# A change to a kernel

A Trainium2 kernel in Tile for eight cores. Each change is traced through the code before it is run; then its result is given, and at the end why.

## The reference

~~~python
import jax, jax.numpy as jnp
from jax import lax
import numpy as np
D_MODEL = 2048
BATCH = 1
SEQ = 256
DEPTH = 1
D_MIX = D_MODEL
D_CONF = D_MIX // 2
D_SC = D_MIX - D_CONF
CONF_KERNEL = 31
SC_KERNEL = 3
D_IN_PROJ = 2 * D_CONF + 3 * D_SC
PEER_HEADS = 8
N_KEYS = 128
N_EXPERTS = N_KEYS * N_KEYS
D_KEY = 256
D_HALF = D_KEY // 2
TOPK_HALF = 16
TOPK = 16
TOKEN_BLOCK = 128
LN_EPS = 1e-5
DEEPNORM_ALPHA = (2.0 * DEPTH) ** 0.25
DEEPNORM_BETA = (8.0 * DEPTH) ** -0.25
kernel_name = 'hybrid_conformer_shortconv_peer_layer'
def layer_norm(x, g, b):
    xf = x.astype(jnp.float32)
    mu = jnp.mean(xf, axis=-1, keepdims=True)
    var = jnp.mean(jnp.square(xf - mu), axis=-1, keepdims=True)
    y = (xf - mu) * lax.rsqrt(var + LN_EPS) * g.astype(jnp.float32) + b.astype(jnp.float32)
    return y.astype(x.dtype)
def causal_depthwise_conv(x, w, b):
    k, c = w.shape
    y = lax.conv_general_dilated(
        x, w[:, None, :].astype(x.dtype), window_strides=(1,), padding=[(k - 1, 0)],
        dimension_numbers=('NWC', 'WIO', 'NWC'), feature_group_count=c)
    return y + b
def peer_block(x_tok, w_q, sub_keys, peer_u, peer_v):
    t = x_tok.shape[0]
    q = (x_tok @ w_q).reshape(t, PEER_HEADS, 2, D_HALF)
    s = jnp.einsum('thpc,hpnc->thpn', q, sub_keys).astype(jnp.float32)
    s1, i1 = lax.top_k(s[:, :, 0], TOPK_HALF)
    s2, i2 = lax.top_k(s[:, :, 1], TOPK_HALF)
    cand = (s1[..., :, None] + s2[..., None, :]).reshape(t, PEER_HEADS, TOPK_HALF * TOPK_HALF)
    top_s, ci = lax.top_k(cand, TOPK)
    e1 = jnp.take_along_axis(i1, ci // TOPK_HALF, axis=-1)
    e2 = jnp.take_along_axis(i2, ci % TOPK_HALF, axis=-1)
    experts = e1 * N_KEYS + e2
    g = jax.nn.softmax(top_s, axis=-1)
    u_sel = peer_u[experts]
    act = jax.nn.gelu(jnp.einsum('td,thkd->thk', x_tok, u_sel), approximate=False)
    coef = act * g.astype(act.dtype)
    v_sel = peer_v[experts]
    return jnp.einsum('thk,thkd->td', coef, v_sel)
def setup_float32(seed: int = 0) -> dict:
    key = jax.random.key(0)
    ks = jax.random.split(key, 20)
    f32 = jnp.float32
    L = DEPTH
    def nrm(k, shape, scale):
        return jax.random.normal(k, shape, f32) * scale
    return {
        'x': jax.random.normal(ks[0], (BATCH, SEQ, D_MODEL), f32),
        'w_in': nrm(ks[1], (L, D_MODEL, D_IN_PROJ), D_MODEL ** -0.5),
        'b_in': nrm(ks[2], (L, D_IN_PROJ), 0.02),
        'conf_conv_w': nrm(ks[3], (L, CONF_KERNEL, D_CONF), CONF_KERNEL ** -0.5),
        'conf_conv_b': nrm(ks[4], (L, D_CONF), 0.02),
        'conf_ln_g': 1.0 + nrm(ks[5], (L, D_CONF), 0.02),
        'conf_ln_b': nrm(ks[6], (L, D_CONF), 0.02),
        'sc_conv_w': nrm(ks[7], (L, SC_KERNEL, D_SC), SC_KERNEL ** -0.5),
        'sc_conv_b': nrm(ks[8], (L, D_SC), 0.02),
        'w_out': nrm(ks[9], (L, D_MIX, D_MODEL), D_MIX ** -0.5 * DEEPNORM_BETA),
        'b_out': nrm(ks[10], (L, D_MODEL), 0.02),
        'ln1_g': 1.0 + nrm(ks[11], (L, D_MODEL), 0.02),
        'ln1_b': nrm(ks[12], (L, D_MODEL), 0.02),
        'w_q': nrm(ks[13], (L, D_MODEL, PEER_HEADS * D_KEY), D_MODEL ** -0.5),
        'sub_keys': nrm(ks[14], (L, PEER_HEADS, 2, N_KEYS, D_HALF), D_HALF ** -0.5),
        'peer_u': nrm(ks[15], (L, N_EXPERTS, D_MODEL), D_MODEL ** -0.5),
        'peer_v': nrm(ks[16], (L, N_EXPERTS, D_MODEL), DEEPNORM_BETA),
        'ln2_g': 1.0 + nrm(ks[17], (L, D_MODEL), 0.02),
        'ln2_b': nrm(ks[18], (L, D_MODEL), 0.02),
    }
def reference_float32(x, w_in, b_in, conf_conv_w, conf_conv_b, conf_ln_g, conf_ln_b,
              sc_conv_w, sc_conv_b, w_out, b_out, ln1_g, ln1_b,
              w_q, sub_keys, peer_u, peer_v, ln2_g, ln2_b):
    splits = [D_CONF, 2 * D_CONF, 2 * D_CONF + D_SC, 2 * D_CONF + 2 * D_SC]
    for l in range(DEPTH):
        h = x @ w_in[l] + b_in[l]
        a_val, a_gate, sc_b, sc_c, sc_h = jnp.split(h, splits, axis=-1)
        a = a_val * jax.nn.sigmoid(a_gate)
        a = causal_depthwise_conv(a, conf_conv_w[l], conf_conv_b[l])
        a = jax.nn.silu(layer_norm(a, conf_ln_g[l], conf_ln_b[l]))
        s = sc_b * causal_depthwise_conv(sc_c * sc_h, sc_conv_w[l], sc_conv_b[l])
        y = jnp.concatenate([a, s], axis=-1) @ w_out[l] + b_out[l]
        x = layer_norm(DEEPNORM_ALPHA * x + y, ln1_g[l], ln1_b[l])
        x_blocks = x.reshape(-1, TOKEN_BLOCK, D_MODEL)
        wq_l, sk_l, u_l, v_l = w_q[l], sub_keys[l], peer_u[l], peer_v[l]
        f = lax.map(lambda xb: peer_block(xb, wq_l, sk_l, u_l, v_l), x_blocks)
        f = f.reshape(x.shape)
        x = layer_norm(DEEPNORM_ALPHA * x + f, ln2_g[l], ln2_b[l])
    return x
_drawn_inputs = setup_float32
def setup_float32(seed=0):
    import zlib
    import numpy as np
    out = dict(_drawn_inputs(seed))
    spreads = {}
    factors = {'conf_ln_g': 2.901, 'conf_ln_b': 3.508, 'sc_conv_b': 2.734, 'ln2_g': 2.826, 'ln2_b': 2.842}
    for name, (base, spread) in spreads.items():
        noise = np.random.default_rng([zlib.crc32(name.encode()), seed]).standard_normal(out[name].shape)
        drawn = base * np.exp(spread * noise) if base else spread * noise
        out[name] = __import__('jax').numpy.asarray(drawn.astype(out[name].dtype))
    for name, factor in factors.items():
        out[name] = (out[name] * factor).astype(out[name].dtype)
    return out
def setup_inputs():
    return {k: jnp.asarray(v).astype(jnp.bfloat16) for k, v in setup_float32(0).items()}
def reference(**inputs):
    out = reference_float32(**{k: v.astype(jnp.float32) for k, v in inputs.items()})
    return jax.tree.map(lambda v: v.astype(jnp.bfloat16), out)
~~~

## The kernel

This version passes the check below. Lines that stand in the diff are not repeated here, as marked.

~~~python
import numpy as np
import ml_dtypes
import concourse.bass as bass
import concourse.tile as tile
from concourse import mybir
BF = mybir.dt.bfloat16
F16 = mybir.dt.float16
F32 = mybir.dt.float32
U32 = mybir.dt.uint32
AF = mybir.ActivationFunctionType
OP = mybir.AluOpType
AX = mybir.AxisListType
GROUPS = [list(range(8))]
ALL = ("core_a", "core_b", "hbm")
ALPHA = 2.0 ** 0.25
EPS = 1e-5
NEG = -3.0e38
def input_shard_spec():
    return {
        "conf_conv_w": (None, None, ALL),
        "conf_conv_b": (None, ALL),
        "sc_conv_w": (None, None, ALL),
        "sc_conv_b": (None, ALL),
        "w_out": (None, None, ALL),
        "b_out": (None, ALL),
        "w_q": (None, None, ALL),
        "sub_keys": (None, ALL, None, None, None),
        "peer_u": (None, ALL, None),
        "peer_v": (None, ALL, None),
    }
def _constants():
# ... lines 32 to 45 stand in the diff
    out = outs[0]
    pid = nc.partition_id()
    pidv = nc.vector.partition_id()
    const_d = nc.inline_tensor(_constants())
    E = mybir.EngineType
    from contextlib import ExitStack
# ... lines 52 to 57 stand in the diff
        st.enter_context(tc.manual_schedule(engines={E.PE, E.Activation, E.DVE, E.SP, E.Pool}))
        def gate(dma, trigger):
            tc.add_manual_dep(dma.ins, trigger.ins.name, mybir.DependencyInfo(mybir.DependencyClass.Sync, mybir.DependencyReason.DATA), reason="send first")
        cst = per.tile([128, 256], BF, name="cst")
        selm = per.tile([128, 1152], BF, name="selm")
        identb = cst[:, 0:128]
        iota = cst[:, 128:256]
# ... lines 65 to 71 stand in the diff
        vecbT = per.tile([128, 48], F32, name="vecbT")
        keysT = per.tile([128, 2, 128], BF, name="keysT")
        r_mine = per.tile([128, 520], F16, name="r_mine")
# ... lines 75 to 82 stand in the diff
        ph1 = p1.__enter__()
        x_sb = ph1.tile([128, 2, 2048], BF, name="x_sb")
        xT = ph1.tile([128, 16, 256], BF, name="xT")
        win = ph1.tile([128, 5, 16, 128], BF, name="win")
        wout = ph1.tile([128, 16, 256], BF, name="wout")
        wq = ph1.tile([128, 16, 256], BF, name="wq")
        diag = ph1.tile([128, 34, 128], BF, name="diag")
        glu = ph1.tile([128, 288], F16, name="glu")
        scp = ph1.tile([128, 258], F16, name="scp")
        sg = ph1.tile([128, 256], F32, name="sg")
        cc_sb = ph1.tile([128, 256], F32, name="cc_sb")
        cs_sb = ph1.tile([128, 256], F32, name="cs_sb")
        sq = ph1.tile([128, 2, 256], BF, name="sq")
        a_mine = ph1.tile([128, 264], F16, name="a_mine")
        s_mine = ph1.tile([128, 256], F16, name="s_mine")
        a_all = ph1.tile([128, 8, 264], F16, name="a_all")
        s_all = ph1.tile([128, 8, 256], F16, name="s_all")
        a_n = ph1.tile([128, 8, 256], F16, name="a_n")
        yT = ph1.tile([128, 8, 256], F16, name="yT")
        keys = ph1.tile([128, 2, 128], BF, name="keys")
        r_all = ph1.tile([128, 8, 520], F16, name="r_all")
        xres = ph1.tile([128, 2, 256], F32, name="xres")
        dum = per.tile([128, 8], F32, name="dum")
        x = ins["x"]
# ... lines 107 to 113 stand in the diff
        nc.vector.memset(vec[:], 0.0)
        nc.vector.memset(vecb[:], 0.0)
        nc.vector.memset(dum[:], 0.0)
        nc.scalar.dma_start(out=cst[:], in_=const_d[:, 0:256])
# ... lines 118 to 134 stand in the diff
        nc.gpsimd.dma_start(out=vecb[32:48, :], in_=ins["ln1_b"][0].rearrange("(a c) -> a c", c=128))
        nc.gpsimd.dma_start(out=keys[:], in_=ins["sub_keys"][0, 0].rearrange("h n c -> n h c"))
        nc.scalar.activation(dum[:, 0:1], dum[:, 1:2], AF.Sigmoid)
        nc.vector.tensor_copy(ident16[:], identb)
        nc.vector.memset(ones16[:], 1.0)
        mhalf = per.tile([128, 2], F32, name="mhalf")
        nc.vector.memset(mhalf[:], -0.5)
        nc.vector.memset(glu[:, 0:30], 0.0)
        nc.vector.memset(scp[:, 0:2], 0.0)
        def x_transpose(tt, h):
            pt = pst.tile([128, 8, 128], BF, name="pt")
            for k in range(8):
                nc.tensor.transpose(pt[:, k], x_sb[:, tt, (h * 8 + k) * 128:(h * 8 + k + 1) * 128], identb)
            dst = xT[:, h * 8:(h + 1) * 8, tt * 128:(tt + 1) * 128]
            if h == 0:
                nc.vector.tensor_copy(dst, pt[:])
            else:
                nc.scalar.copy(dst, pt[:])
        x_transpose(0, 0)
        x_transpose(0, 1)
        x_transpose(1, 0)
        x_transpose(1, 1)
        pv = pst.tile([128, 128], BF, name="pt")
        nc.tensor.transpose(pv[:], vec[:], identb)
        nc.vector.tensor_copy(vecT[:], pv[:, 0:48])
        def col(i):
            return vecT[:, i:i + 1]
# ... lines 162 to 168 stand in the diff
                hp[s] = psm.tile([128, 256], F32, name="mm")
            for k in range(lo, hi):
                nc.tensor.matmul(hp[s][:], lhsT=win[:, s, k, :], rhs=xT[:, k, :], start=(k == 0), stop=(k == 15))
        in_proj(1)
        nc.scalar.activation(sg[:], hp[1][:], AF.Sigmoid, bias=col(1))
        in_proj(0)
        nc.vector.scalar_tensor_tensor(glu[:, 30:286], hp[0][:], col(0), sg[:], OP.add, OP.mult)
        nc.scalar.activation(dum[:, 0:1], dum[:, 1:2], AF.Silu)
        pv2 = pst.tile([128, 128], BF, name="pt")
        nc.tensor.transpose(pv2[:], vecb[:], identb)
        nc.vector.tensor_copy(vecbT[:], pv2[:, 0:48])
        pk = pst.tile([128, 2, 128], BF, name="pt")
        for h in range(2):
            nc.tensor.transpose(pk[:, h], keys[:, h], identb)
        nc.vector.tensor_copy(keysT[:], pk[:])
        for k in range(3):
            nc.vector.tensor_scalar(diag[:, 31 + k], identb, col(37 + k), None, OP.mult)
        pc = psm.tile([128, 256], F32, name="mm")
        for k in range(31):
            nc.tensor.matmul(pc[:], lhsT=diag[:, k], rhs=glu[:, k:k + 256], start=(k == 0), stop=(k == 30))
        nc.scalar.activation(sq[:, 0], pc[:], AF.Square, bias=col(36))
        nc.vector.tensor_scalar(a_mine[:, 0:256], pc[:], col(36), None, OP.add)
        def send_stats(dst, v_list, q_list, n):
            ps = psm.tile([128, 4], F32, name="mm")
            m = len(v_list)
            for tt in range(2):
                for o, lst in ((0, v_list), (2, q_list)):
                    for j in range(m):
                        nc.tensor.matmul(ps[:, o + tt:o + tt + 1], lhsT=lst[j][:, tt * 128:(tt + 1) * 128], rhs=ones16[:, 0:1], start=(j == 0), stop=(j == m - 1))
            d32 = dst.bitcast(F32)
            nc.vector.tensor_scalar(d32[:, 0:2], ps[:, 0:2], 1.0 / n, None, OP.mult)
            nc.scalar.activation(d32[:, 2:4], ps[:, 2:4], AF.Copy, bias=EPS / 8, scale=1.0 / n)
        in_proj(3, 0, 4)
        send_stats(a_mine[:, 256:264], [a_mine[:, 0:256]], [sq[:, 0]], 1024)
        def bcast(cc, i, dst, src):
            return cc.remote_dma_broadcast_einops(dst[:].bitcast(U32), src[:].bitcast(U32), remote_sem=cc.sems[i], repeat="R p f -> S p R f")
# ... lines 205 to 211 stand in the diff
            nc.vector.scalar_tensor_tensor(scp[:, 2:258], hp[4][:], col(4), cc_sb[:], OP.add, OP.mult)
            for j in range(2):
                nc.vector.tensor_scalar(
                    xres[:, j], xT[:, bass.ds(pidv * 2 + j, 1), :].rearrange("p a t -> p (a t)"), ALPHA, col(41 + j), OP.mult, OP.add
                )
            in_proj(2)
            pc2 = psm.tile([128, 256], F32, name="mm")
            for k in range(3):
                nc.tensor.matmul(pc2[:], lhsT=diag[:, 31 + k], rhs=scp[:, k:k + 256], start=(k == 0), stop=(k == 2))
            nc.scalar.activation(cs_sb[:], pc2[:], AF.Identity, bias=col(40))
            nc.vector.scalar_tensor_tensor(s_mine[:], hp[2][:], col(2), cs_sb[:], OP.add, OP.mult)
            inc_s = bcast(cc, 1, s_all, s_mine)
# ... lines 224 to 244 stand in the diff
                    nc.scalar.copy(dst, pt[:])
        def ln_rows(every, off, slot, base):
            t = tiny[:, base:base + 16]
            nc.vector.tensor_reduce(t[:, 0:4], every[:, :, off:off + 8].bitcast(F32).rearrange("p r s -> p s r"), AX.X, OP.add)
            for tt in range(2):
                nc.vector.scalar_tensor_tensor(t[:, 4 + tt:5 + tt], t[:, tt:tt + 1], t[:, tt:tt + 1], t[:, 2 + tt:3 + tt], OP.mult, OP.subtract)
            nc.vector.tensor_scalar(t[:, 4:6], t[:, 4:6], -1.0, EPS, OP.mult, OP.max)
            nc.gpsimd.tensor_tensor(t[:, 8:10], t[:, 4:6], mhalf[:], OP.pow)
            dg = per.tile([128, 4, 128], F16, name="dg")
            nc.vector.tensor_tensor(t[:, 10:12], t[:, 0:2], t[:, 8:10], OP.mult)
            for j in range(2):
                nc.vector.tensor_scalar(dg[:, j], ident16[:], t[:, 8 + j:9 + j], None, OP.mult)
            psa = psm.tile([128, 256], F32, name="mm")
            nc.tensor.matmul(psa[:], lhsT=ones16[:], rhs=dg[:, 0:2].rearrange("p a b -> p (a b)"), start=True, stop=True)
            nc.scalar.copy(lnb[:, slot, :], psa[:])
            for j in range(2, 4):
                nc.vector.tensor_scalar(dg[:, j], ident16[:], t[:, 8 + j:9 + j], None, OP.mult)
            psb = psm.tile([128, 256], F32, name="mm")
            nc.tensor.matmul(psb[:], lhsT=ones16[:], rhs=dg[:, 2:4].rearrange("p a b -> p (a b)"), start=True, stop=True)
            nc.scalar.copy(lnb[:, slot + 1, :], psb[:])
        ln_rows(a_all, 256, 0, 0)
        po = [psm.tile([128, 256], F32, name="mm") for _ in range(2)]
# ... lines 267 to 273 stand in the diff
            nc.vector.tensor_tensor(a_n[:, s8], a_n[:, s8], lnb[:, 1:2, :].to_broadcast([128, 2, 256]), OP.subtract)
            if hh % 2 == 0:
                for j in range(hh * 2, hh * 2 + 2):
                    nc.scalar.activation(yT[:, j], a_n[:, j], AF.Silu, bias=colb(8 + j), scale=colb(j))
            else:
                for j in range(hh * 2, hh * 2 + 2):
                    nc.vector.tensor_scalar(a_n[:, j], a_n[:, j], colb(j), colb(8 + j), OP.mult, OP.add)
                nc.scalar.activation(yT[:, s8], a_n[:, s8], AF.Silu)
            for k in range(hh * 2, hh * 2 + 2):
                for j in range(2):
                    nc.tensor.matmul(po[j][:], lhsT=wout[:, k, j * 128:(j + 1) * 128], rhs=yT[:, k, :], start=False, stop=(k == 7))
# ... lines 285 to 292 stand in the diff
            cc.wait_inc(cc.sems[0], inc, acquire=[r_all[:]])
        gate(load_u(1), trig_r)
        for et in range(2, 5):
            load_u(et)
        ln_rows(r_all, 512, 2, 16)
        transpose_u(1, "aa")
        pq2 = [psm.tile([128, 256], F32, name="mm") for _ in range(2)]
        pA = [psm.tile([128, 256], F32, name="mm") for _ in range(2)]
        for R in range(8):
            v = x1T[:, 2 * R:2 * R + 2]
# ... lines 303 to 323 stand in the diff
            load_u(et)
        for j in range(2):
            nc.scalar.activation(gel[:, j], pA[j][:], AF.Gelu)
        pss = psm.tile([128, 4, 128], F32, name="mm")
# ... lines 328 to 334 stand in the diff
        cand = p2.tile([128, 2, 256], F32, name="cand")
# ... lines 336 to 365 stand in the diff
                top[:, 2 * tt + 1, :].unsqueeze(1).to_broadcast([128, 16, 16]),
# ... lines 367 to 525 stand in the diff
~~~

## The check

Each version is built for the chip and then run in the instruction-level simulator with its race detector on. The run must end, and the outputs must be finite and agree with the reference within bounds. A version can fail by a data race, a semaphore race, a deadlock, NaN or inf, wrong values, a read of memory that it has not written, or a refusal by the build. The simulator fills memory that was never written with NaN and refuses most reads of bytes that still belong to an earlier tile. Tile gives a tile its slot at its first write; tiles of one tag take their slots in the order in which the code first writes them, while other ready work may be reordered; a deadlock over slots is found when the kernel is built.

## Change 1, to the kernel above

~~~diff
--- before.py
+++ after.py
@@ -32,14 +32,10 @@
     c = np.zeros((128, 128 * 11), np.float32)
     c[:, 0:128] = np.eye(128)
     c[:, 128:256] = np.arange(128)[None, :]
-    for ch in range(4):
-        for tt in range(2):
-            base = 256 + (ch * 2 + tt) * 128
-            for r in range(8):
-                for a in range(16):
-                    c[r * 16 + a, base + ch * 32 + tt * 16 + a] = 1.0
     p = np.arange(128)
-    c[:, 1280:1408] = 0.25 * ((p[:, None] % 32) == (p[None, :] % 32))
+    for g in range(8):
+        c[p, 256 + g * 128 + g * 16 + p % 16] = 1.0
+    c[:, 1280:1408] = 0.125 * ((p[:, None] % 16) == (p[None, :] % 16))
     return c.astype(ml_dtypes.bfloat16)
 def kernel(tc, ins, outs):
     nc = tc.nc
@@ -52,6 +48,7 @@
     with ExitStack() as st:
         per = st.enter_context(tc.sbuf_pool(name="per", bufs=1))
         ust = st.enter_context(tc.sbuf_pool(name="ust", bufs=5))
+        utp = st.enter_context(tc.sbuf_pool(name="utp", bufs=16))
         pst = st.enter_context(tc.psum_pool(name="pst", bufs=2))
         psm = st.enter_context(tc.psum_pool(name="psm", bufs=5))
         psf = st.enter_context(tc.psum_pool(name="psf", bufs=1))
@@ -65,7 +62,6 @@
         ident16 = per.tile([128, 128], F16, name="ident16")
         ones16 = per.tile([128, 128], F16, name="ones16")
         comb = per.tile([128, 128], F32, name="comb")
-        UT = per.tile([128, 16, 2048], BF, name="UT")
         vec = per.tile([128, 128], BF, name="vec")
         vecb = per.tile([128, 128], BF, name="vecb")
         vecT = per.tile([128, 48], F32, name="vecT")
@@ -75,8 +71,8 @@
         x1T = per.tile([128, 16, 256], F16, name="x1T")
         lnb = per.tile([128, 4, 256], F16, name="lnb")
         tiny = per.tile([128, 96], F32, name="tiny")
-        g2 = per.tile([128, 512], BF, name="g2")
-        b2 = per.tile([128, 512], BF, name="b2")
+        g2 = per.tile([128, 256], BF, name="g2")
+        b2 = per.tile([128, 256], BF, name="b2")
         qT = per.tile([128, 2, 256], F16, name="qT")
         s_sb = per.tile([128, 4, 128], F32, name="s_sb")
         p1 = tc.sbuf_pool(name="p1", bufs=1)
@@ -107,7 +103,8 @@
         w_in = ins["w_in"]
         win_v = w_in[0].rearrange("(k p) (s c) -> p s k c", p=128, s=5)
         peer_u = ins["peer_u"][0].rearrange("(e p) d -> e p d", p=128)
-        peer_v = ins["peer_v"][0].rearrange("(e p) d -> p e d", p=128)
+        peer_v = ins["peer_v"][0].rearrange("(e p) d -> e p d", p=128)
+        w_out_v = ins["w_out"][0].rearrange("(k p) c -> p k c", p=128)
         b_in = ins["b_in"][0].rearrange("(s c) -> s c", s=5)
         def load_win(s, lo, hi):
             return nc.sync.dma_start(out=win[:, s, lo:hi], in_=win_v[:, s, lo:hi, bass.ds(pid * 128, 128)])
@@ -118,17 +115,18 @@
         for tt in range(2):
             nc.sync.dma_start(out=x_sb[:, tt, :], in_=x[0, tt * 128:(tt + 1) * 128, :])
         nc.scalar.dma_start(out=vec[5:36, :], in_=ins["conf_conv_w"][0])
-        nc.gpsimd.dma_start(out=vec[36:37, :], in_=ins["conf_conv_b"][:, :])
-        nc.gpsimd.dma_start(out=vec[0:5, :], in_=b_in[:, bass.ds(pid * 128, 128)])
+        nc.scalar.dma_start(out=vec[36:37, :], in_=ins["conf_conv_b"][:, :])
         nc.gpsimd.dma_start(out=vec[37:40, :], in_=ins["sc_conv_w"][0])
         nc.gpsimd.dma_start(out=vec[40:41, :], in_=ins["sc_conv_b"][:, :])
         nc.gpsimd.dma_start(out=vec[41:43, :], in_=ins["b_out"][0].rearrange("(a c) -> a c", c=128))
+        nc.gpsimd.dma_start(out=vec[0:5, :], in_=b_in[:, bass.ds(pid * 128, 128)])
         load_win(1, 0, 8)
         load_win(1, 8, 16)
         load_win(0, 0, 8)
         load_win(0, 8, 16)
         load_win(3, 0, 16)
         load_win(4, 0, 16)
+        load_win(2, 0, 16)
         nc.gpsimd.dma_start(out=vecb[0:8, :], in_=ins["conf_ln_g"][0].rearrange("(a c) -> a c", c=128))
         nc.gpsimd.dma_start(out=vecb[8:16, :], in_=ins["conf_ln_b"][0].rearrange("(a c) -> a c", c=128))
         nc.gpsimd.dma_start(out=vecb[16:32, :], in_=ins["ln1_g"][0].rearrange("(a c) -> a c", c=128))
@@ -162,7 +160,10 @@
         def colb(i):
             return vecbT[:, i:i + 1]
         for k in range(31):
-            nc.vector.tensor_scalar(diag[:, k], identb, col(5 + k), None, OP.mult)
+            if k < 26:
+                nc.vector.tensor_scalar(diag[:, k], identb, col(5 + k), None, OP.mult)
+            else:
+                nc.scalar.activation(diag[:, k], identb, AF.Copy, scale=col(5 + k))
         hp = {}
         def in_proj(s, lo=0, hi=16):
             if lo == 0:
@@ -205,7 +206,8 @@
         with tc.collective(replica_groups=GROUPS, shared_outs=[a_all[:], s_all[:]], sems=2) as cc:
             inc_a = bcast(cc, 0, a_all, a_mine)
             trig_a = cc.last_trigger
-            gate(load_win(2, 0, 16), trig_a)
+            gate(nc.sync.dma_start(out=wout[:, 8:16], in_=w_out_v[:, 8:16]), trig_a)
+            nc.sync.dma_start(out=wout[:, 0:8], in_=w_out_v[:, 0:8])
             in_proj(3, 4, 16)
             nc.scalar.activation(cc_sb[:], hp[3][:], AF.Identity, bias=col(3))
             in_proj(4)
@@ -224,21 +226,20 @@
             trig_s = cc.last_trigger
             cc.wait_inc(cc.sems[0], inc_a, acquire=[a_all[:]])
             cc.wait_inc(cc.sems[1], inc_s, acquire=[s_all[:]])
-        d = nc.sync.dma_start(out=wout[:, 8:16], in_=ins["w_out"][0].rearrange("(k p) c -> p k c", p=128)[:, 8:16])
-        gate(d, trig_s)
-        nc.sync.dma_start(out=wout[:, 0:8], in_=ins["w_out"][0].rearrange("(k p) c -> p k c", p=128)[:, 0:8])
         un = {}
         def load_u(et):
             un[et] = ust.tile([128, 2048], BF, name="un")
             return nc.sync.dma_start(out=un[et][:], in_=peer_u[et])
-        load_u(0)
+        gate(load_u(0), trig_s)
         nc.sync.dma_start(out=wq[:], in_=ins["w_q"][0].rearrange("(k p) c -> p k c", p=128))
+        UT = {}
         def transpose_u(et, engines):
+            UT[et] = utp.tile([128, 16, 128], BF, name="ut")
             for h in range(2):
                 pt = pst.tile([128, 8, 128], BF, name="pt")
                 for k in range(8):
                     nc.tensor.transpose(pt[:, k], un[et][:, (h * 8 + k) * 128:(h * 8 + k + 1) * 128], identb)
-                dst = UT[:, h * 8:(h + 1) * 8, et * 128:(et + 1) * 128]
+                dst = UT[et][:, h * 8:(h + 1) * 8, :]
                 if engines[h] == "v":
                     nc.vector.tensor_copy(dst, pt[:])
                 else:
@@ -267,7 +268,7 @@
         for j in range(2):
             for k in range(8):
                 nc.tensor.matmul(po[j][:], lhsT=wout[:, 8 + k, j * 128:(j + 1) * 128], rhs=s_all[:, k, :], start=(k == 0), stop=False)
-        transpose_u(0, "vv")
+        transpose_u(0, "aa")
         for hh in range(4):
             s8 = slice(hh * 2, hh * 2 + 2)
             nc.vector.tensor_tensor(a_n[:, s8], a_all[:, s8, 0:256], lnb[:, 0:1, :].to_broadcast([128, 2, 256]), OP.mult)
@@ -285,8 +286,8 @@
         for j in range(2):
             nc.vector.tensor_tensor(r_mine[:, j * 256:(j + 1) * 256], po[j][:], xres[:, j], OP.add)
             nc.scalar.activation(sq[:, j], r_mine[:, j * 256:(j + 1) * 256], AF.Square)
+        send_stats(r_mine[:, 512:520], [r_mine[:, 0:256], r_mine[:, 256:512]], [sq[:, 0], sq[:, 1]], 2048)
         nc.scalar.activation(dum[:, 0:1], dum[:, 1:2], AF.Gelu)
-        send_stats(r_mine[:, 512:520], [r_mine[:, 0:256], r_mine[:, 256:512]], [sq[:, 0], sq[:, 1]], 2048)
         with tc.collective(replica_groups=GROUPS, shared_outs=[r_all[:]], sems=1) as cc:
             inc = bcast(cc, 0, r_all, r_mine)
             trig_r = cc.last_trigger
@@ -303,21 +304,23 @@
             rv = r_all[:, R, 0:512].rearrange("p (j t) -> p j t", j=2)
             nc.vector.tensor_tensor(v, rv, lnb[:, 2:3, :].to_broadcast([128, 2, 256]), OP.mult)
             nc.vector.tensor_tensor(v, v, lnb[:, 3:4, :].to_broadcast([128, 2, 256]), OP.subtract)
-            k = 2 * R
-            nc.vector.tensor_scalar(x1T[:, k], x1T[:, k], colb(16 + k), colb(32 + k), OP.mult, OP.add)
-            k = 2 * R + 1
-            nc.scalar.activation(x1T[:, k], x1T[:, k], AF.Identity, bias=colb(32 + k), scale=colb(16 + k))
+            for k in (2 * R, 2 * R + 1):
+                if k % 4 == 0:
+                    nc.vector.tensor_scalar(x1T[:, k], x1T[:, k], colb(16 + k), colb(32 + k), OP.mult, OP.add)
+                else:
+                    nc.scalar.activation(x1T[:, k], x1T[:, k], AF.Identity, bias=colb(32 + k), scale=colb(16 + k))
             for k in (2 * R, 2 * R + 1):
                 for j in range(2):
                     nc.tensor.matmul(pq2[j][:], lhsT=wq[:, k, j * 128:(j + 1) * 128], rhs=x1T[:, k, :], start=(k == 0), stop=(k == 15))
                 for j in range(2):
-                    nc.tensor.matmul(pA[j][:], lhsT=UT[:, k, j * 128:(j + 1) * 128], rhs=x1T[:, k, :], start=(k == 0), stop=(k == 15))
+                    nc.tensor.matmul(pA[j][:], lhsT=UT[j][:, k], rhs=x1T[:, k, :], start=(k == 0), stop=(k == 15))
         nc.vector.tensor_copy(qT[:, 0], pq2[0][:])
         nc.scalar.copy(qT[:, 1], pq2[1][:])
         p1.__exit__(None, None, None)
         p2 = st.enter_context(tc.sbuf_pool(name="p2", bufs=1, reuse_waits="tile"))
         p2r = st.enter_context(tc.sbuf_pool(name="p2r", bufs=3, reuse_waits="tile"))
-        vst = st.enter_context(tc.sbuf_pool(name="vst", bufs=5, reuse_waits="tile"))
+        ohp = st.enter_context(tc.sbuf_pool(name="ohp", bufs=9, reuse_waits="tile"))
+        vst = st.enter_context(tc.sbuf_pool(name="vst", bufs=9, reuse_waits="tile"))
         gel = p2.tile([128, 16, 256], F16, name="gel")
         transpose_u(2, "aa")
         for et in range(5, 8):
@@ -328,7 +331,8 @@
         for tt in range(2):
             for j in range(2):
                 nc.tensor.matmul(pss[:, tt * 2 + j], lhsT=qT[:, j, tt * 128:(tt + 1) * 128], rhs=keysT[:, j], start=True, stop=True)
-        nc.vector.tensor_copy(s_sb[:], pss[:])
+        nc.vector.tensor_copy(s_sb[:, 0:2], pss[:, 0:2])
+        nc.scalar.copy(s_sb[:, 2:4], pss[:, 2:4])
         top = p2.tile([128, 4, 16], F32, name="top")
         idx = p2.tile([128, 4, 16], U32, name="idx")
         rep = p2.tile([128, 4, 128], F32, name="rep")
@@ -336,30 +340,26 @@
         crep = p2.tile([128, 2, 256], F32, name="crep")
         ctop = p2.tile([128, 2, 16], F32, name="ctop")
         cidx = p2.tile([128, 2, 16], U32, name="cidx")
+        ge = p2.tile([128, 2, 16], F32, name="ge")
+        sel = [p2.tile([128, 48], F16, name=f"sel{t}") for t in range(2)]
+        selr = [p2.tile([16, 8, 48], F16, name=f"selr{t}") for t in range(2)]
+        selc = p2.tile([16, 2, 3, 128], F16, name="selc")
+        selT = [p2.tile([128, 3, 16], F32, name=f"selT{t}") for t in range(2)]
+        ab = p2.tile([128, 2, 2, 16], U32, name="ab")
+        abf = p2.tile([128, 2, 2, 16], F16, name="abf")
+        idf = p2.tile([128, 4, 16], F16, name="idf")
+        oh = p2.tile([128, 2, 16, 16], F16, name="oh")
+        gsend = [p2.tile([128, 8, 16, 16], F16, name=f"gsend{t}") for t in range(2)]
+        grecv = [p2.tile([128, 8, 16, 16], F16, name=f"grecv{t}") for t in range(2)]
         def top16(vals, tv, ti, scratch):
             nc.vector.max(tv[:, 0:8], vals)
             nc.vector.max_index(ti[:, 0:8], tv[:, 0:8], vals)
             nc.vector.match_replace(scratch, tv[:, 0:8], vals, NEG)
             nc.vector.max(tv[:, 8:16], scratch)
             nc.vector.max_index(ti[:, 8:16], tv[:, 8:16], scratch)
-        def experts(et):
-            ps = psm.tile([128, 256], F32, name="mm")
-            for k in range(16):
-                nc.tensor.matmul(ps[:], lhsT=UT[:, k, et * 128:(et + 1) * 128], rhs=x1T[:, k, :], start=(k == 0), stop=(k == 15))
-            nc.scalar.activation(gel[:, et], ps[:], AF.Gelu)
-        vts = {}
-        def load_v(c, h):
-            vts[c, h] = vst.tile([128, 8, 512], BF, name="vt")
-            return nc.sync.dma_start(out=vts[c, h][:], in_=peer_v[:, h * 8:(h + 1) * 8, c * 512:(c + 1) * 512])
-        def step(et):
-            if et + 1 < 16:
-                transpose_u(et + 1, "aa")
-                if et + 6 < 16:
-                    load_u(et + 6)
-            experts(et)
-        for n in range(4):
-            top16(s_sb[:, n], top[:, n], idx[:, n], rep[:, n])
-        for tt in range(2):
+        def topk(tt):
+            for n in (2 * tt, 2 * tt + 1):
+                top16(s_sb[:, n], top[:, n], idx[:, n], rep[:, n])
             nc.vector.tensor_tensor(
                 cand[:, tt].rearrange("p (a b) -> p a b", a=16),
                 top[:, 2 * tt, :].unsqueeze(2).to_broadcast([128, 16, 16]),
@@ -367,159 +367,188 @@
                 OP.add,
             )
             top16(cand[:, tt], ctop[:, tt], cidx[:, tt], crep[:, tt])
-        nm = tiny[:, 32:34]
-        se = tiny[:, 34:36]
-        ge = p2.tile([128, 2, 16], F32, name="ge")
-        nc.vector.tensor_scalar(nm, ctop[:, :, 0], -1.0, None, OP.mult)
-        sel = p2.tile([128, 2, 48], F16, name="sel")
-        ab = p2.tile([128, 2, 2, 16], U32, name="ab")
-        nc.vector.tensor_scalar(ab[:, :, 0], cidx[:], 4, None, OP.logical_shift_right)
-        nc.vector.tensor_scalar(ab[:, :, 1], cidx[:], 15, None, OP.bitwise_and)
-        abf = p2.tile([128, 4, 16], F16, name="abf")
-        nc.vector.tensor_copy(abf[:], ab[:].rearrange("p t h k -> p (t h) k"))
-        idf = p2.tile([128, 4, 16], F16, name="idf")
-        nc.vector.tensor_copy(idf[:], idx[:])
-        oh = p2.tile([128, 4, 16, 16], F16, name="oh")
-        nc.vector.tensor_tensor(
-            oh[:].rearrange("p n k s -> p (n k) s"), abf[:].rearrange("p n k -> p (n k)").unsqueeze(2).to_broadcast([128, 64, 16]),
-            iota[:, 0:16].unsqueeze(1).to_broadcast([128, 64, 16]), OP.is_equal)
-        nc.vector.tensor_tensor(oh[:], oh[:], idf[:].unsqueeze(2).to_broadcast([128, 4, 16, 16]), OP.mult)
-        with nc.allow_low_precision(reason="exact small integers"):
-            nc.vector.tensor_reduce(sel[:, :, 0:32], oh[:].rearrange("p (t h) k s -> p t (h k) s", t=2), AX.X, OP.add)
-        for et in range(2, 6):
-            step(et)
-        for tt in range(2):
-            nc.scalar.activation(ge[:, tt], ctop[:, tt], AF.Exp, bias=nm[:, tt:tt + 1], accum_out=se[:, tt:tt + 1])
-        nc.vector.reciprocal(se, se)
-        for tt in range(2):
-            nc.vector.tensor_scalar(sel[:, tt, 32:48], ge[:, tt], se[:, tt:tt + 1], None, OP.mult)
-        selr = p2.tile([16, 8, 2, 48], F16, name="selr")
-        with tc.collective(replica_groups=GROUPS, shared_outs=[selr[:]], sems=1) as cc:
-            inc = cc.remote_dma_broadcast_einops(selr[:], sel[:], remote_sem=cc.sems[0], rearrange="R (S a) t c -> S a R t c")
-            cc.wait_inc(cc.sems[0], inc, acquire=[selr[:]])
-        step(6)
-        step(7)
-        xo = p2.tile([128, 16, 32], F16, name="xo")
-        for tt in range(2):
-            nc.vector.tensor_copy(xo[:, :, tt * 16:(tt + 1) * 16], x1T[:, :, bass.ds(pidv * 16 + tt * 128, 16)])
-        pr = psf.tile([128, 512], F32, name="pr")
-        for k in range(16):
-            c, b = k // 4, k % 4
-            nc.tensor.matmul(pr[c * 32:(c + 1) * 32, b * 128:(b + 1) * 128], lhsT=xo[:, k], rhs=ident16[:], start=True, stop=True,
-                             skip_group_check=True)
-        zres = p2.tile([128, 512], F32, name="zres")
-        nc.vector.tensor_scalar(zres[:], pr[:], ALPHA, None, OP.mult)
-        step(8)
-        selc = p2.tile([16, 2, 3, 128], F16, name="selc")
-        for tt in range(2):
-            nc.vector.tensor_copy(selc[:, tt].rearrange("p c (r k) -> p c r k", r=8), selr[:, :, tt, :].rearrange("p r (c k) -> p c r k", c=3))
-        pq = pst.tile([128, 3, 2, 16], F16, name="pt")
-        for tt in range(2):
+            nm = tiny[:, 32 + tt:33 + tt]
+            se = tiny[:, 34 + tt:35 + tt]
+            nc.vector.tensor_scalar(nm, ctop[:, tt, 0:1], -1.0, None, OP.mult)
+            nc.scalar.activation(ge[:, tt], ctop[:, tt], AF.Exp, bias=nm, accum_out=se)
+            nc.vector.tensor_scalar(ab[:, tt, 0], cidx[:, tt], 4, None, OP.logical_shift_right)
+            nc.vector.tensor_scalar(ab[:, tt, 1], cidx[:, tt], 15, None, OP.bitwise_and)
+            nc.vector.tensor_copy(abf[:, tt], ab[:, tt])
+            nc.vector.tensor_copy(idf[:, 2 * tt:2 * tt + 2], idx[:, 2 * tt:2 * tt + 2])
+            nc.vector.tensor_tensor(
+                oh[:].rearrange("p n k s -> p (n k) s"), abf[:, tt].rearrange("p n k -> p (n k)").unsqueeze(2).to_broadcast([128, 32, 16]),
+                iota[:, 0:16].unsqueeze(1).to_broadcast([128, 32, 16]), OP.is_equal)
+            nc.vector.tensor_tensor(oh[:], oh[:], idf[:, 2 * tt:2 * tt + 2].unsqueeze(2).to_broadcast([128, 2, 16, 16]), OP.mult)
+            with nc.allow_low_precision(reason="exact small integers"):
+                nc.vector.tensor_reduce(sel[tt][:, 0:32], oh[:].rearrange("p n k s -> p (n k) s"), AX.X, OP.add)
+            nc.vector.reciprocal(se, se)
+            nc.vector.tensor_scalar(sel[tt][:, 32:48], ge[:, tt], se, None, OP.mult)
+            with tc.collective(replica_groups=GROUPS, shared_outs=[selr[tt][:]], sems=1) as cc:
+                inc = cc.remote_dma_broadcast_einops(selr[tt][:], sel[tt][:], remote_sem=cc.sems[0], rearrange="R (S a) c -> S a R c")
+                cc.wait_inc(cc.sems[0], inc, acquire=[selr[tt][:]])
+        last = {}
+        def experts(et):
+            ps = psm.tile([128, 256], F32, name="mm")
+            for k in range(16):
+                nc.tensor.matmul(ps[:], lhsT=UT[et][:, k], rhs=x1T[:, k, :], start=(k == 0), stop=(k == 15))
+            last[et] = nc.scalar.activation(gel[:, et], ps[:], AF.Gelu)
+        vts = {}
+        def load_v(et, after):
+            if et < 9:
+                vts[et] = vst.tile([128, 2048], BF, name="vt")
+            else:
+                vts[et] = utp.tile([128, 2048], BF, name="vt2", tag="ut")
+            gate(nc.sync.dma_start(out=vts[et][:], in_=peer_v[et]), last[after])
+        def step(et):
+            if et + 1 < 16:
+                transpose_u(et + 1, "aa")
+                if et + 6 < 16:
+                    load_u(et + 6)
+            experts(et)
+            if 3 <= et < 15:
+                load_v(et - 3, et - 1)
+        def selections(tt):
+            nc.vector.tensor_copy(selc[:, tt].rearrange("p c (r k) -> p c r k", r=8), selr[tt][:].rearrange("p r (c k) -> p c r k", c=3))
+            pq = pst.tile([128, 3, 16], F16, name="pt")
             for c in range(3):
-                nc.tensor.transpose(pq[:, c, tt], selc[:, tt, c], ident16[0:16, 0:16])
-        selT = p2.tile([128, 3, 32], F32, name="selT")
-        nc.vector.tensor_copy(selT[:], pq[:].rearrange("p c t a -> p c (t a)"))
-        gsend = p2.tile([128, 8, 16, 32], F16, name="gsend", tag="gx")
-        grecv = p2.tile([128, 8, 16, 32], F16, name="grecv")
-        ohp = st.enter_context(tc.sbuf_pool(name="ohp", bufs=9, reuse_waits="tile"))
-        def group(q4):
+                nc.tensor.transpose(pq[:, c], selc[:, tt, c], ident16[0:16, 0:16])
+            nc.vector.tensor_copy(selT[tt][:], pq[:])
+        def onehots(tt, q4):
             ps = psm.tile([128, 4, 128], F32, name="mm")
             for u in range(4):
                 t = q4 * 4 + u
                 e1 = ohp.tile([128, 128], F16, name="e1")
                 e2 = ohp.tile([128, 128], F16, name="e2")
-                nc.vector.tensor_scalar(e1[:], iota, selT[:, 0, t:t + 1], None, OP.is_equal)
-                nc.vector.tensor_scalar(e2[:], iota, selT[:, 1, t:t + 1], selT[:, 2, t:t + 1], OP.is_equal, OP.mult)
+                nc.vector.tensor_scalar(e1[:], iota, selT[tt][:, 0, t:t + 1], None, OP.is_equal)
+                nc.vector.tensor_scalar(e2[:], iota, selT[tt][:, 1, t:t + 1], selT[tt][:, 2, t:t + 1], OP.is_equal, OP.mult)
                 nc.tensor.matmul(ps[:, u], lhsT=e2[:], rhs=e1[:], start=True, stop=True)
             nc.scalar.copy(
-                gsend[:, :, :, q4 * 4:(q4 + 1) * 4].rearrange("p s i t -> p (s i) t"),
+                gsend[tt][:, :, :, q4 * 4:(q4 + 1) * 4].rearrange("p s i t -> p (s i) t"),
                 ps[:].rearrange("p t i -> p i t"))
+        def g_exchange(tt):
+            with tc.collective(replica_groups=GROUPS, shared_outs=[grecv[tt][:]], sems=1) as cc:
+                inc = cc.remote_dma_broadcast_einops(
+                    grecv[tt][:].rearrange("p r i t -> p r (i t)"), gsend[tt][:].rearrange("p r i t -> p r (i t)"),
+                    remote_sem=cc.sems[0], rearrange="R p S f -> S p R f")
+                cc.wait_inc(cc.sems[0], inc, acquire=[grecv[tt][:]])
+        coef = gel
+        def coefs(tt, lo, hi):
+            for et in range(lo, hi):
+                v = coef[:, et, tt * 128:(tt + 1) * 128].rearrange("p (r a) -> p r a", r=8)
+                nc.vector.tensor_tensor(v, v, grecv[tt][:, :, et, :], OP.mult)
+        topk(0)
+        step(2)
+        step(3)
+        step(4)
+        topk(1)
+        step(5)
+        selections(0)
+        step(6)
+        onehots(0, 0)
+        step(7)
+        selections(1)
+        onehots(0, 1)
+        onehots(0, 2)
+        step(8)
+        onehots(0, 3)
+        g_exchange(0)
+        onehots(1, 0)
         step(9)
-        for q4 in range(4):
-            group(q4)
-            if q4 % 2 == 1:
-                step(10 + q4 // 2)
-        for q4 in range(4, 8):
-            group(q4)
-            if q4 % 2 == 1:
-                step(10 + q4 // 2)
-        for c in range(4):
-            for h in range(2):
-                load_v(c, h) if c * 2 + h < 5 else None
-        with tc.collective(replica_groups=GROUPS, shared_outs=[grecv[:]], sems=1) as cc:
-            inc = cc.remote_dma_broadcast_einops(
-                grecv[:].rearrange("p r i t -> p r (i t)"), gsend[:].rearrange("p r i t -> p r (i t)"),
-                remote_sem=cc.sems[0], rearrange="R p S f -> S p R f")
-            cc.wait_inc(cc.sems[0], inc, acquire=[grecv[:]])
+        onehots(1, 1)
+        onehots(1, 2)
+        step(10)
+        onehots(1, 3)
+        g_exchange(1)
+        xz = []
+        for tt in range(2):
+            z0 = p2.tile([128, 2176], F16, name=f"xz{tt}")
+            nc.gpsimd.memset(z0[:], 0.0)
+            nc.vector.tensor_scalar(
+                z0[:].rearrange("p (c x) -> p c x", x=272)[:, :, 0:256].rearrange("p c (b y) -> p c b y", y=128)[:, :, :, 0:16],
+                x1T[:, :, bass.ds(pidv * 16 + tt * 128, 16)].rearrange("p (c b) a -> p c b a", b=2), ALPHA, None, OP.mult)
+            xz.append(z0)
+        nc.gpsimd.dma_start(out=selm[:], in_=const_d[:, 256:1408])
+        for c in range(8):
+            sl = slice(c * 16, (c + 1) * 16)
+            nc.gpsimd.dma_start(out=g2[sl, :], in_=ins["ln2_g"][0:1, c * 256:(c + 1) * 256].to_broadcast([16, 256]))
+            nc.gpsimd.dma_start(out=b2[sl, :], in_=ins["ln2_b"][0:1, c * 256:(c + 1) * 256].to_broadcast([16, 256]))
+        step(11)
+        step(12)
+        step(13)
+        coefs(0, 0, 13)
         step(14)
         step(15)
-        coef = gel
-        for et in range(16):
-            nc.vector.tensor_tensor(
-                coef[:, et].rearrange("p (t r a) -> p t r a", t=2, r=8),
-                gel[:, et].rearrange("p (t r a) -> p t r a", t=2, r=8),
-                grecv[:, :, et, :].rearrange("p r (t a) -> p t r a", t=2), OP.mult)
-        nc.gpsimd.dma_start(out=selm[:], in_=const_d[:, 256:1408])
-        for c in range(4):
-            sl = slice(c * 32, (c + 1) * 32)
-            nc.gpsimd.dma_start(out=g2[sl, :], in_=ins["ln2_g"][0:1, c * 512:(c + 1) * 512].to_broadcast([32, 512]))
-            nc.gpsimd.dma_start(out=b2[sl, :], in_=ins["ln2_b"][0:1, c * 512:(c + 1) * 512].to_broadcast([32, 512]))
-        pf = psf.tile([128, 512], F32, name="pr")
-        n = 0
-        pend = []
-        def collect():
-            m, fr = pend.pop(0)
-            nc.tensor.matmul(pf[:], lhsT=selm[:, m * 128:(m + 1) * 128], rhs=fr[:], start=(m == 0), stop=(m == 7))
-        for c in range(4):
-            for tt in range(2):
-                ps = psm.tile([128, 512], F32, name="mm")
-                for et in range(16):
-                    nc.tensor.matmul(ps[:], lhsT=coef[:, et, tt * 128:(tt + 1) * 128], rhs=vts[c, et // 8][:, et % 8], start=(et == 0), stop=(et == 15))
-                if tt == 1:
-                    for h in range(2):
-                        i = c * 2 + 5 + h
-                        if i < 8:
-                            load_v(i // 2, i % 2)
-                if pend:
-                    collect()
-                fs = p2r.tile([128, 512], F16, name="fs")
-                fr = p2r.tile([128, 512], F16, name="fr")
-                nc.scalar.copy(fs[:], ps[:])
-                with tc.collective(replica_groups=GROUPS, shared_outs=[fr[:]], sems=1) as cc:
-                    inc = cc.remote_dma_broadcast_einops(fr[:], fs[:], remote_sem=cc.sems[0], rearrange="R (S a) f -> S (R a) f")
-                    cc.wait_inc(cc.sems[0], inc, acquire=[fr[:]])
-                pend.append((n, fr))
-                n += 1
+        for et in range(12, 16):
+            load_v(et, et - 1)
+        coefs(0, 13, 16)
+        coefs(1, 0, 16)
+        pfs = {}
+        def residual(tt):
+            pfs[tt] = psf.tile([128, 256], F32, name="pr")
+            for b in range(2):
+                for c2 in range(8):
+                    nc.tensor.matmul(pfs[tt][:, b * 128:(b + 1) * 128], lhsT=xz[tt][:, (2 * c2 + b) * 128:(2 * c2 + b + 1) * 128], rhs=ident16[:],
+                                     start=(c2 == 0), stop=False, skip_group_check=True)
+        frs = {}
+        def second(tt, c):
+            ps = psm.tile([128, 512], F32, name="mm")
+            for et in range(16):
+                nc.tensor.matmul(ps[:], lhsT=coef[:, et, tt * 128:(tt + 1) * 128], rhs=vts[et][:, c * 512:(c + 1) * 512], start=(et == 0), stop=(et == 15))
+            fs = p2r.tile([128, 512], F16, name="fs")
+            fr = p2r.tile([128, 512], F16, name="fr")
+            nc.scalar.copy(fs[:], ps[:])
+            with tc.collective(replica_groups=GROUPS, shared_outs=[fr[:]], sems=1) as cc:
+                inc = cc.remote_dma_broadcast_einops(fr[:], fs[:], remote_sem=cc.sems[0], rearrange="R (S a) f -> S (R a) f")
+                cc.wait_inc(cc.sems[0], inc, acquire=[fr[:]])
+            frs[tt, c] = fr
+        def collect(tt, c):
+            for h in range(2):
+                g = 2 * c + h
+                nc.tensor.matmul(pfs[tt][:], lhsT=selm[:, g * 128:(g + 1) * 128], rhs=frs[tt, c][:, h * 256:(h + 1) * 256], start=False, stop=(g == 7),
+                                 skip_group_check=True)
+        def final_norm(tt):
+            pf = pfs[tt]
+            t = tiny[:, 40 + tt * 16:56 + tt * 16]
+            bs, mv, rs = t[:, 0:6], t[:, 6:8], t[:, 8:9]
+            nc.vector.bn_stats(bs, pf[:])
+            nc.vector.bn_aggr(mv, bs)
+            nc.vector.scalar_tensor_tensor(mv[:, 1:2], mv[:, 0:1], mv[:, 0:1], mv[:, 1:2], OP.mult, OP.add)
+            pcmb = psm.tile([128, 2], F32, name="mm")
+            nc.tensor.matmul(pcmb[:], lhsT=comb[:], rhs=mv, start=True, stop=True)
+            cm = t[:, 10:12]
+            nc.vector.tensor_copy(cm, pcmb[:])
+            nc.vector.scalar_tensor_tensor(rs, cm[:, 0:1], cm[:, 0:1], cm[:, 1:2], OP.mult, OP.subtract)
+            nc.vector.tensor_scalar(rs, rs, -1.0, 0.0, OP.mult, OP.max)
+            nc.vector.tensor_scalar(rs, rs, EPS, None, OP.add)
+            nc.gpsimd.tensor_tensor(rs, rs, mhalf[:, 0:1], OP.pow)
+            z = p2.tile([128, 256], F32, name=f"z{tt}")
+            nc.vector.scalar_tensor_tensor(z[:], pf[:], cm[:, 0:1], g2[:], OP.subtract, OP.mult)
+            zo = p2.tile([128, 256], BF, name=f"zo{tt}")
+            nc.vector.scalar_tensor_tensor(zo[:], z[:], rs, b2[:], OP.mult, OP.add)
+            zall = p2.tile([128, 8, 256], BF, name=f"zall{tt}")
+            with tc.collective(replica_groups=GROUPS, shared_outs=[zall[:]], sems=1) as cc:
+                inc = bcast(cc, 0, zall, zo)
+                cc.wait_inc(cc.sems[0], inc, acquire=[zall[:]])
+            for c2 in range(8):
+                eng = nc.sync if c2 % 2 == 0 else nc.gpsimd
+                eng.dma_start(
+                    out=out[0, tt * 128:(tt + 1) * 128, c2 * 256:(c2 + 1) * 256].rearrange("(r a) f -> a r f", a=16),
+                    in_=zall[c2 * 16:(c2 + 1) * 16])
         nc.vector.tensor_copy(comb[:], selm[:, 1024:1152])
-        collect()
-        z = p2.tile([128, 512], F32, name="z")
-        nc.vector.tensor_tensor(z[:], pf[:], zres[:], OP.add)
-        bs = tiny[:, 40:46]
-        mv = tiny[:, 46:48]
-        nc.vector.bn_stats(bs, z[:])
-        nc.vector.bn_aggr(mv, bs)
-        nc.vector.scalar_tensor_tensor(mv[:, 1:2], mv[:, 0:1], mv[:, 0:1], mv[:, 1:2], OP.mult, OP.add)
-        pcmb = psm.tile([128, 2], F32, name="mm")
-        nc.tensor.matmul(pcmb[:], lhsT=comb[:], rhs=mv, start=True, stop=True)
-        cm = tiny[:, 50:52]
-        nc.vector.tensor_copy(cm, pcmb[:])
-        rs = tiny[:, 52:53]
-        nc.vector.scalar_tensor_tensor(rs, cm[:, 0:1], cm[:, 0:1], cm[:, 1:2], OP.mult, OP.subtract)
-        nc.vector.tensor_scalar(rs, rs, -1.0, 0.0, OP.mult, OP.max)
-        nc.vector.tensor_scalar(rs, rs, EPS, None, OP.add)
-        nc.gpsimd.tensor_tensor(rs, rs, mhalf[:, 0:1], OP.pow)
-        nc.vector.tensor_scalar(z[:], z[:], cm[:, 0:1], rs, OP.subtract, OP.mult)
-        nc.vector.tensor_tensor(z[:], z[:], g2[:], OP.mult)
-        zo = p2.tile([128, 512], BF, name="zo")
-        nc.vector.tensor_tensor(zo[:], z[:], b2[:], OP.add)
-        zall = p2.tile([128, 8, 512], BF, name="zall", tag="gx")
-        with tc.collective(replica_groups=GROUPS, shared_outs=[zall[:]], sems=1) as cc:
-            inc = bcast(cc, 0, zall, zo)
-            cc.wait_inc(cc.sems[0], inc, acquire=[zall[:]])
-        for c in range(4):
-            for tt in range(2):
-                p0 = c * 32 + tt * 16
-                eng = nc.sync if tt == 0 else nc.scalar
-                eng.dma_start(
-                    out=out[0, tt * 128:(tt + 1) * 128, c * 512:(c + 1) * 512].rearrange("(r a) f -> a r f", a=16),
-                    in_=zall[p0:p0 + 16])
+        residual(0)
+        second(0, 0)
+        for c in range(1, 4):
+            second(0, c)
+            collect(0, c - 1)
+        second(1, 0)
+        collect(0, 3)
+        final_norm(0)
+        residual(1)
+        second(1, 1)
+        collect(1, 0)
+        second(1, 2)
+        collect(1, 1)
+        second(1, 3)
+        collect(1, 2)
+        collect(1, 3)
+        final_norm(1)
~~~

### Trace

1. The diff, hunk by hunk:
   - Constants: eight 128-column selectors replace four channel by two token ones. The averaging block becomes 0.125 on equal p % 16.
   - Pools: `utp` (16 slots) replaces `UT`, and `g2`/`b2` halve.
   - Loads: `peer_v` becomes `e p d`, `load_win(2)` moves early, `wout` loads are gated on `trig_a`, and `load_u(0)` on `trig_s`.
   - `diag` and `x1T` work moves partly to ScalarE. `transpose_u` writes per-expert tiles.
   - Top-k, selection, one-hot and exchange split by `tt`, with `sel`, `selr`, `selT`, `gsend` and `grecv` per half.
   - V loads: nine `vst` slots, then seven in tag "ut".
   - The residual enters PSUM by matmul from `xz`. `collect`, `final_norm` and the output are done per `tt`, with `pfs` in tag "pr".

2. Constants. For g = 0, partition r*16+a sets column 256+a; for g = 7 it sets column 256+112+a. So `selm` block g sums the eight senders into partition g*16+a, and block 8 (column 1280) averages the eight partitions with equal a. `comb` copies `selm[:, 1024:1152]`, which is that block. These agree with `g2`/`b2`, filled as 16 rows per 256-column chunk.

3. Tag "ut". UT[0] to UT[13] are first written by step(12), whose `transpose_u(et + 1, "aa")` makes UT[13]. Then `load_v(9, 11)` takes slot 15. Step(13) writes UT[14] into slot 16, and vt2 for 10 reuses UT[0], whose last reader is the `pA` loop. Step(14) puts UT[15] in UT[1]'s slot and V 11 in UT[2]'s, read last by experts(2). V 12 to 15 take UT[3] to UT[6]. Every release needed precedes in code order, and both shapes hold 4096 bytes. No cycle appears here.

4. `gate(..., last[after])`: the first call is step(3), `load_v(0, 2)`, with last[2] set in step(2). A middle call, step(8), uses last[7]. The last, `load_v(15, 14)`, follows step(14). In the load queue step(3) also has `load_u(9)`, which needs un[4]'s slot; `transpose_u(4)` comes just before it. The waits point backwards.

5. Does space suffice? Phase two, per partition, tiles padded to 32 bytes: `per`, with `dg`, is 22112; `ust` 20480; `utp` 65536. `p2` has gel 8192, candidate and top-k tiles 7040, sel/selr/selc/selT 3648, ab/abf/idf 512, oh 1024, gsend and grecv 16384, xz 8704, z 2048, zo 1024, zall 8192, which is 56768. `p2r` is 6144, `ohp` 4608, `vst` 36864. The total is 212512 bytes against about 212,800 usable. It fits by about 300 bytes. Phase one has 95572 bytes in `p1`, below the 104384 of the phase-two pools, so it is smaller.

6. `xz` layout. The view uses x=272 over 2176 = 8 * 272 columns. Data for chunk c, half b starts at 272c + 128b = (2c+b)*128 + 16c. Thus the lhsT slice (2c2+b) holds the data in columns 16*c2 to 16*c2+15 and zeros elsewhere from `nc.gpsimd.memset(z0[:], 0.0)`. For c2 = 7, b = 1 the slice ends at 2048, inside the tile. The matmul against `ident16` gives ALPHA * x1 at partition 16*c2+a, column b*128+x. The values offered are right.

7. Does the accumulation keep them? The lines are `for b in range(2): for c2 in range(8):` with `start=(c2 == 0), stop=False`, writing `pfs[tt][:, b * 128:(b + 1) * 128]`. The tile is [128, 256] F32, 1 KiB, in one 2 KiB bank.
   - b = 0, c2 = 0: start clears the bank's written bits, writes columns 0–127 and sets their bits.
   - b = 0, c2 = 1 to 7: these add; columns 0–127 hold the residual.
   - b = 1, c2 = 0: start is true again. The Trainium skill's PSUM page states that such a matmul clears the bits over the whole bank on every quadrant written, not merely its own columns. M is 128, so all four quadrants are covered. The bits of columns 0–127 are now clear, though their data remains.
   - b = 1, c2 = 1 to 7: only bits of columns 128–255 are set.

8. Next comes `nc.tensor.matmul(pfs[tt][:], ... start=False, stop=(g == 7)` with g = 0, over columns 0–255. Where the bit is clear it overwrites: columns 0–127 become the g = 0 contribution and the residual there is lost. Columns 128–255 add correctly. For g = 1 to 7 everything adds. Could anything restore the residual in between? `second` writes only "mm" banks, and `final_norm` adds no x1 term; the old `zres` addition is removed. `skip_group_check=True` stands on both matmuls, so the group check is not what would refuse this. The fault recurs for tt = 1.

9. Effect: in each 256-feature chunk, the first 128 features lose ALPHA * x1, and the row statistics in `bn_stats` shift too. ALPHA is 1.19 and x1 is layer-normalised with about unit spread, so half the outputs are grossly off but finite.

10. Other places. `fr` has three slots: second(0,3) needs frs[0,0], collected after second(0,1); second(1,0) needs frs[0,1], collected after second(0,2). `residual(1)` takes the single "pr" slot after `final_norm(0)`, whose `z` line is pf's last reader. In `z`, only `pf` is a PSUM tensor; `cm` and `g2` are in SBUF. The `pow` on GpSimd touches only SBUF. PSUM pools remain 2 + 5 + 1 = 8 banks. `send_stats` also restarts columns in one bank, yet each group there is finished before the next start, so nothing later accumulates on a cleared bit.

11. Weighing: space is tight yet sums under the limit, and the slot orders close. The residual loss in steps 7 and 8 is certain on every schedule, since the PE executes these matmuls in order. The forecast is finite outputs with wrong values.

Verdict before the run: it gives wrong values (chance of passing: 5 in 100).

### Result

The version gave wrong values.

~~~text
AssertionError: relative error 7.390655e-01 > 2e-2
assert 0.739065466848058 < 0.02
~~~

## Trying a fix

Steps 7 and 8 found this fault. The message's 7.390655e-01, printed again as 0.739065466848058 against 0.02, is one overall error: `residual` opens a second `start` at b = 1, c2 = 0. A repair needs exactly one clearing matmul per `pfs[tt]`.

~~~diff
--- before.py
+++ after.py
@@ -489,5 +489,5 @@
                 for c2 in range(8):
                     nc.tensor.matmul(pfs[tt][:, b * 128:(b + 1) * 128], lhsT=xz[tt][:, (2 * c2 + b) * 128:(2 * c2 + b + 1) * 128], rhs=ident16[:],
-                                     start=(c2 == 0), stop=False, skip_group_check=True)
+                                     start=(b == 0 and c2 == 0), stop=False, skip_group_check=True)
         frs = {}
         def second(tt, c):
~~~

The only start clears the whole bank before either half is written. At b = 1, c2 = 0 the bits of columns 128 to 255 are clear, so it overwrites stale data; the other seven add. Columns 0 to 127 keep set bits, and all eight `collect` matmuls add to the residual in both halves. Counts, slots and space are unchanged. The chief risk is another value fault in the split selection or final norm, hidden behind this large error; their indices agree with the token layout. Chance of passing: 90 in 100.

The patched version passed the check.

The run confirms that the patched version builds, ends and agrees with the reference; it was not run on a chip. The patch cures the fault and gives up nothing of the change. "A repair needs exactly one clearing matmul" is too strict: on trn2, a VectorE `memset` of `pfs[tt]` to zero with `start=False` on every matmul into it would also serve.

## Why change 1 failed

The deciding rule is on the Trainium skill's PSUM page: a starting matmul clears the written bits of the whole 2 KiB bank on every quadrant it writes, and a later non-starting matmul overwrites where a bit is clear. Before the change, the full-width `collect` alone accumulated in `pf`, with one start at m = 0, and VectorE added `zres`. A chip would be harmed too, since the page describes this clearing as measured on trn2, with no error raised.

The trace in hindsight. The forecast was right. Steps 7 and 8 decided it, by following the written bits through the second start and into `collect` at g = 0. The patched version passes with that second start removed and nothing else altered, so no other fault was hidden behind it that the check would find.

Step 5's phase-two sum holds. Its terms, 22112 + 20480 + 65536 + 56768 + 6144 + 4608 + 36864, give 212512, which is about 300 bytes under the about 212,800 usable. In `p2`, the candidate and top-k tiles are `top` 256, `idx` 256, `rep` 2048, `cand` 2048, `crep` 2048, `ctop` 128, `cidx` 128 and `ge` 128, which make 7040, and the other terms also recount. Every tile of `per` is printed, and together they give 22112. The 95572 bytes given for `p1` are the unpadded sum; with tiles padded to 32 bytes it is 95616, still below 104384.

Step 2 has a false column: for g = 7 the line `c[p, 256 + g * 128 + g * 16 + p % 16] = 1.0` sets column 256 + 896 + 112 + a, not 256 + 112 + a. Its conclusion stands, since 112 + a is the column within selector block 7.

The runs settle the doubts on space and slots in steps 3 to 5: the kernel was built and ended both times.

To carry over. When several column ranges of one PSUM bank accumulate across separate loops, count the starting matmuls per bank and quadrant: a second start on another range makes the next non-starting matmul onto the first range overwrite it instead of adding.
